# A change to a kernel

A Trainium2 kernel in raw Bass. Each change is traced through the code before it is run; then its result is given, and at the end why.

## The inputs

From the reference program:

~~~python
D_MODEL = 1024
BATCH = 1
SEQ = 2048
DEPTH = 1
DEC_BATCH = 8
DEC_SEQ = 8
PAST_LEN = 16384
PAGE_SIZE = 128
D_MIX = D_MODEL
D_A = D_MIX // 2
D_B = D_MIX - D_A
HEAD_DIM_A = 128
N_HEADS_A = D_A // HEAD_DIM_A
CHUNK = 128
SSM_GROUP = 16
N_SSM_GROUPS = D_B // SSM_GROUP
SSM_STATE = 64
N_EXPERT_GROUPS = 4
EXPERTS_PER_GROUP = 8
N_EXPERTS = N_EXPERT_GROUPS * EXPERTS_PER_GROUP
TOP_K_INNER = 2
D_EXPERT = D_MODEL // 4
EXPERT_BLOCK = 128
EPS = 1e-6
kernel_name = 'hymba_gmlp_s5_hmoe_step'
~~~

The reference program's inputs, by name, type and shape:

~~~text
x_prompt: float32 [1, 2048, 1024]
x_sample: float32 [8, 8, 1024]
state_ssm_re: float32 [1, 8, 32, 64]
state_ssm_im: float32 [1, 8, 32, 64]
c_prompt: float32 [1, 1024]
c_sample: float32 [8, 1024]
w_ada: float32 [1, 1024, 6144]
b_ada: float32 [1, 6144]
g_norm1: float32 [1, 1024]
g_norm2: float32 [1, 1024]
w_in: float32 [1, 1024, 1536]
ln_g: float32 [1, 4, 128]
ln_b: float32 [1, 4, 128]
w_s: float32 [1, 4, 128, 128]
b_s: float32 [1, 4, 128]
lam_re: float32 [1, 32, 64]
lam_im: float32 [1, 32, 64]
log_dt: float32 [1, 32]
ssm_b_re: float32 [1, 32, 64, 16]
ssm_b_im: float32 [1, 32, 64, 16]
ssm_c_re: float32 [1, 32, 16, 64]
ssm_c_im: float32 [1, 32, 16, 64]
ssm_d: float32 [1, 32, 16]
w_glu: float32 [1, 512, 512]
b_glu: float32 [1, 512]
w_out: float32 [1, 1024, 1024]
w_group: float32 [1, 1024, 4]
b_group: float32 [1, 4]
w_expert: float32 [1, 1024, 32]
b_expert: float32 [1, 32]
w1: float32 [1, 32, 1024, 256]
w3: float32 [1, 32, 1024, 256]
w2: float32 [1, 32, 256, 1024]
g_final: float32 [1024]
~~~

## The kernel

This version passes the check below. Parts that the changes do not touch are left out, as marked.

~~~python
from contextlib import ExitStack
import numpy as np
import concourse.bass as bass
from concourse import mybir
F32 = mybir.dt.float32
F32R = mybir.dt.float32r
I32 = mybir.dt.int32
U32 = mybir.dt.uint32
ACT = mybir.ActivationFunctionType
ALU = mybir.AluOpType
AX = mybir.AxisListType
ds = bass.ds
P = 128
D = 1024
KD = D // P
SEQ = 2048
NSEQ = 8
DSEQ = 8
TP = SEQ // P
NS = NSEQ * DSEQ
NT = TP + 1
TOK = SEQ + NS
DA = 512
# ... lines 24 to 26 left out
GC = 16
ST = 64
PAIRS = G // 2
Q = 8
NCH = SEQ // Q
# ... lines 32 to 34 left out
NE = EG * EPG
DE = 256
# ... lines 37 to 50 left out
        self.x_prompt = t["x_prompt"]
# ... lines 52 to 57 left out
        self.b_ada = t["b_ada"]
        self.g_norm1 = t["g_norm1"]
        self.g_norm2 = t["g_norm2"]
        self.w_in = t["w_in"]
        self.ln_g = t["ln_g"]
        self.ln_b = t["ln_b"]
        self.w_s = t["w_s"]
# ... lines 65 to 68 left out
        self.ssm_b_re = t["ssm_b_re"]
        self.ssm_b_im = t["ssm_b_im"]
# ... lines 71 to 95 left out
        self.sb, self.psum, self.sem = sb, psum, sem
class Steps:
    def __init__(self, eng, sem, done=0):
        self.eng, self.sem, self.done, self.count = eng, sem, done, 0
    def did(self, ins):
        ins.then_inc(self.sem, 1)
        self.done = self.done + 1
        self.count += 1
    def link(self, ins):
        self.did(ins)
        self.eng.wait_ge(self.sem, self.done)
# ... lines 107 to 110 left out
def fan(ap, shape):
    return ap.unsqueeze(len(shape) - 1).to_broadcast(shape)
def build(nc, a, o):
    ctx = ExitStack()
    with ctx:
        ctx.enter_context(nc.allow_non_contiguous_dma(reason="small parameter loads"))
        def sb(stack, name, shape, dt=F32):
            return stack.enter_context(nc.sbuf_tensor(name, shape, dt))
        def psum(stack, name, shape):
            return stack.enter_context(nc.psum_tensor(name, shape, F32))
        def sem(name):
            t = names.enter_context(nc.semaphore(name))
            used.append(t)
            return t
        def dram(name, shape, dt=F32):
            return nc.dram_tensor(name, shape, dt, kind="Internal").ap()
        S = Shared(sb, psum, sem)
        S.ada_d = dram("ada_rows", (9, 6 * D))
        S.kpad_d = dram("toeplitz_rows", (GC, G, 2 * P))
        S.a_d = dram("gmlp_rows", (TOK, DA))
        S.s_d = dram("s5_in_rows", (TOK, DA))
        S.y_d = dram("s5_out_rows", (SEQ, DA))
        S.ys_d = dram("s5_out_sample", (G * NSEQ, P))
        S.h2_d = dram("moe_in_rows", (TOK, D))
        S.x2_d = dram("x2_rows", (TOK, D))
        S.rot_d = dram("rotations", (P, PAIRS, 2, NCH))
        S.yb_d = dram("expert_rows", (NBLK * P, D))
        S.ident = sb(ctx, "ident", [P, P])
# ... lines 139 to 146 stand in the diff
            del used[:]
            s5(nc, S, a, o)
        spent.close()
        spent, names = names, ExitStack()
        S.spent = range(used[0].num, used[-1].num + 1)
        assert [t.num for t in used] == list(S.spent)
        S.raw = sb(ctx, "expert_raw", [P, 2, 3, KD * DE])
        S.w_in = [[sem(f"w{t}_loaded{q}") for q in range(2)] for t in ("1", "3", "2")]
        S.slot_d = dram("slot_tokens", (NE * CAP, P), I32)
        S.eid = sb(ctx, "expert_ids", [P, NT, 2])
        S.slotf = sb(ctx, "slots", [P, NT, 2])
        S.gdiff = sb(ctx, "group_diffs", [P, NT, EG])
        S.ediff = sb(ctx, "expert_diffs", [P, NT])
        S.count = sb(ctx, "picked_so_far", [P, 2, NE])
        S.ones = sb(ctx, "ones", [P, P])
        S.e32 = sb(ctx, "e32", [P, NE])
        mixout(nc, S, a)
        spent.close()
        S.dest = sb(ctx, "dest", [P, NT, 2], I32)
        S.gates = sb(ctx, "gates", [P, NT, 2])
        S.slot_tok = sb(ctx, "slot_tok", [P, COLS], I32)
        S.n_blocks = sb(ctx, "n_blocks", [1, 1], I32)
        S.block_run = sb(ctx, "block_run", [1, COLS], I32)
        S.block_split = sb(ctx, "block_split", [1, COLS], I32)
        S.block_next = sb(ctx, "block_next", [1, COLS], I32)
# ... lines 172 to 175 left out
def tables(S, stack):
    sb = S.sb
    S.m_re = sb(stack, "m_re", [P, PAIRS, 9, GC])
    S.m_im = sb(stack, "m_im", [P, PAIRS, 9, GC])
    S.wx = sb(stack, "wx", [P, PAIRS, 2, P])
    S.decay = sb(stack, "decay", [P, PAIRS])
    S.a8_re = sb(stack, "a8_re", [P, PAIRS])
    S.a8_im = sb(stack, "a8_im", [P, PAIRS])
    S.na8_im = sb(stack, "na8_im", [P, PAIRS])
    S.ws = sb(stack, "ws", [P, HEADS, P])
# ... lines 186 to 203 stand in the diff
        dt = sb(st, "dt", [PAIRS, 2])
        lam_dt = sb(st, "lam_dt", [PAIRS, 2, P])
        tmp = [sb(st, f"tmp{i}", [P, PAIRS]) for i in range(8)]
# ... lines 207 to 210 left out
        b_in = sb(st, "b_in", [P, 2, PAIRS, GC])
        bb = sb(st, "bb", [P, 2, PAIRS, GC])
        c_in = sb(st, "c_in", [P, 2, 2, P])
        cc = sb(st, "cc", [P, 2, PAIRS, GC])
        big1 = sb(st, "big1", [P, PAIRS, 9, GC])
        big2 = sb(st, "big2", [P, PAIRS, 9, GC])
# ... lines 217 to 223 stand in the diff
        ws_in = sb(st, "ws_in", [P, HEADS, P])
        vk = sb(st, "vk", [P, G, P])
        v = [vk[:, 0:PAIRS, :].rearrange("p a (s h) -> p a s h", s=Q),
             vk[:, PAIRS:G, :].rearrange("p a (s h) -> p a s h", s=Q)]
        rot = sb(st, "rot_all", [P, PAIRS, 2, NCH])
# ... lines 229 to 234 stand in the diff
        ws_cp, ws_mask, ws_blk = sem("ws_copied"), sem("ws_masked"), sem("ws_blocks")
        ada_free = sem("ada_bank_free")
        act_s, pe_s, dve_s, ada_mm, rows_ok, rows_out = (sem("setup_act"), sem("setup_pe"), sem("setup_dve"), sem("ada_mm"), sem("ada_rows_ready"), sem("ada_rows_stored"))
        k_ok, k_out, chan = sem("k0_ready"), sem("k0_stored"), sem("dve_chain")
        w_view = a.w_ada[0].rearrange("(k p) n -> p k n", p=P)
        with nc.Block() as block:
            @block.sync
            def _(sp):
                def load_ada(n):
                    sp.dma_start(wada[:, n % WB, :, :], w_view[:, :, n * 512:(n + 1) * 512]).then_inc(w_s[n % WB], 16)
                sp.dma_start(c9[0:1, :], a.c_prompt).then_inc(c_in_s, 16)
                sp.dma_start(c9[1:9, :], a.c_sample).then_inc(c_in_s, 16)
# ... lines 247 to 268 stand in the diff
                    r = slice(q * DSEQ, (q + 1) * DSEQ)
# ... lines 270 to 289 stand in the diff
                                           base=0, pattern=[[-1, P]], channel_multiplier=1))
                pool.memset(zero[:, :], 0.0).then_inc(z_k0, 1)
# ... lines 292 to 298 left out
                def imag_step(n):
                    if n == 1:
                        pool.wait_ge(powers_ok, 1)
                        pool.wait_ge(act_s, 8)
                        im.did(pool.tensor_tensor(m_im, fan(pw_im[:, :, :], s9), cc[:, 0, :, :].unsqueeze(2).to_broadcast(s9), ALU.mult))
                    if n == 2:
                        im.link(pool.tensor_tensor(t9, fan(pw_re[:, :, :], s9), cc[:, 1, :, :].unsqueeze(2).to_broadcast(s9), ALU.mult))
                    if n == 3:
# ... lines 307 to 323 stand in the diff
                act.wait_ge(c_in_s, 32)
                st_ = Steps(act, act_s)
# ... lines 326 to 333 left out
                for i, t in enumerate((a.ssm_c_re, a.ssm_c_im)):
# ... lines 335 to 339 left out
                for i in range(2):
                    act.wait_ge(pe_s, 3 + i)
                    st_.did(act.activation(cc[:, i, :, :].rearrange("p a o -> p (a o)"), pm[:, i, 256:512], ACT.Copy))
# ... lines 343 to 365 stand in the diff
                pe.wait_ge(id_steps, 2)
                pe.wait_ge(act_s, 1)
                for k in range(KD):
                    last = pe.transpose(pm[:, 0, k * 9:(k + 1) * 9], sc9[:, k * P:(k + 1) * P], ident[0:9, 0:9])
                ps.did(last)
                pe.wait_ge(chan, 5)
                for i in range(4):
# ... lines 373 to 391 stand in the diff
                    for h in range(2):
                        last = pe.transpose(pm[:, i, 256 + h * P:256 + (h + 1) * P], c_in[:, i, h, :], ident[:, :])
                    ps.did(last)
                pe.wait_ge(small, 16 * N_SMALL)
# ... lines 396 to 402 stand in the diff
                        pe.wait_ge(act_s, 8)
                    if n >= 2:
                        pe.wait_ge(act_s, 9 + n - 2)
                    for q in range(4):
# ... lines 407 to 412 stand in the diff
                    if n >= 2:
                        pe.wait_ge(act_s, 15 + n)
                    for q in range(4):
                        g = 8 * (n // 2) + 2 * q + n % 2
                        r = slice((g % 2) * ST, (g % 2) * ST + ST)
                        for i, m in enumerate((S.m_re, S.m_im)):
                            last = pe.matmul(pm[0:GC, 2 + n % 2, q * P:(q + 1) * P], bb[r, i, g // 2, :],
# ... lines 420 to 426 stand in the diff
                dv = Steps(dve, dve_s)
                def tt(out, x, y, op):
                    ch.link(dve.tensor_tensor(out, x, y, op))
                def cmul(o_re, o_im, x_re, x_im, y_re, y_im, t, shape=None):
                    ch.did(dve.tensor_tensor(o_re, x_re, y_re, ALU.mult))
                    ch.did(dve.tensor_tensor(o_im, x_re, y_im, ALU.mult))
                    tt(t, x_im, y_im, ALU.mult)
# ... lines 434 to 441 stand in the diff
                    for g in range(2):
                        half = slice(g * ST, (g + 1) * ST)
# ... lines 444 to 446 left out
                dv.did(dve.tensor_copy(T[0], pm[:, 1, 2 * PAIRS:3 * PAIRS]))
                ch.did(dve.tensor_copy(lr[:, :], pm[:, 1, 0:PAIRS]))
                ch.did(dve.tensor_copy(li[:, :], pm[:, 1, PAIRS:2 * PAIRS]))
                ch.link(dve.tensor_copy(T[1], pm[:, 1, 3 * PAIRS:4 * PAIRS]))
                ch.link(dve.tensor_scalar(T[5], T[1], 1.0 / TWO_PI, MAGIC, ALU.mult, ALU.add))
                ch.link(dve.tensor_scalar(T[5], T[5], MAGIC, None, ALU.subtract))
                for part in (PI_HI, PI_MID):
                    ch.link(dve.scalar_tensor_tensor(out=T[1], in0=T[5], scalar=-part, in1=T[1], op0=ALU.mult, op1=ALU.add))
# ... lines 455 to 487 left out
                dve.wait_ge(small, 16 * N_SMALL)
                cmul(bb[:, 0, :, :], bb[:, 1, :, :], fan(T[2], s3), fan(T[6], s3), b_in[:, 0, :, :], b_in[:, 1, :, :], t256)
# ... lines 490 to 521 left out
                while n < NCH:
                    if n == NCH // 4:
                        dve.wait_ge(act_s, 24)
                        dve.tensor_tensor(k0[:, :, 0:GC], k0[:, :, 0:GC], dtmp[:, :, :], ALU.add).then_inc(k_ok, 1)
                    if n == NCH // 2:
                        dve.sem_inc(rot_ok, 1)
# ... lines 528 to 531 left out
                    if 2 * n < NCH:
                        cmul(u, w, x, y, x, y, T[2])
                    n, i = 2 * n, i + 1
                dve.sem_inc(rot_ok, 1)
# ... lines 536 to 540 left out
        last = pe.matmul(out, left(1, k), right(0, k), start=False, stop=k == n - 1)
    return last
def prompt_loop(eng, first, body, after=None):
    for b in range(2):
        body(first + b, (first + b) // 2, (first + b) % 2)
    with eng.Fori(1, 7) as j:
        if after is not None:
            after(j)
        for b in range(2):
            t = first + b
# ... lines 551 to 556 left out
        c.link(eng.scalar_tensor_tensor(out=x, in0=y, scalar=y, in1=t, op0=ALU.mult, op1=ALU.mult))
        c.link(eng.scalar_tensor_tensor(out=y, in0=x, scalar=1.5, in1=y, op0=ALU.add, op1=ALU.mult))
# ... lines 559 to 564 left out
        c.link(eng.scalar_tensor_tensor(out=t, in0=t, scalar=-0.5, in1=x, op0=ALU.mult, op1=ALU.mult))
        c.link(eng.scalar_tensor_tensor(out=y, in0=t, scalar=1.5, in1=y, op0=ALU.add, op1=ALU.mult))
INVS = 2 + 3 * 3
# ... lines 568 to 584 stand in the diff
        v = sb(st, "v", [P, DA])
        u = sb(st, "u", [P, DA])
        a_row = sb(st, "a_row", [P, DA])
        s_row = sb(st, "s_row", [P, DA])
# ... lines 589 to 592 left out
        pV = S.psum(st, "ps_v", [P, 512])
        pU = S.psum(st, "ps_u", [P, 512])
        pS = S.psum(st, "ps_s", [P, 512])
# ... lines 596 to 610 stand in the diff
            return slice(n % RAW * KD // RAW, (n % RAW + 1) * KD // RAW)
        def cols(n):
            c = (1, 0, 2)[n // RAW]
            return slice(c * DA, (c + 1) * DA)
        def rows_of(i):
            return NS if isinstance(i, int) and i == TP else P
        def dr(t, i):
            return t[TP * P:TOK, :] if isinstance(i, int) and i == TP else t[ds(i * P, P), :]
# ... lines 619 to 635 stand in the diff
                    sp.dma_start(dr(S.s_d, i), s_row[0:r, :]).then_inc(s_out, 16)
                    sp.wait_ge(a_ok, i + 1)
                    sp.dma_start(dr(S.a_d, i), a_row[0:r, :]).then_inc(a_out, 16)
                def step(i, n, b):
                    sp.wait_ge(hT_mm, i + 1)
                    sp.dma_start(x[:, b, :], x_rows[ds((i + 2) * P, P), :]).then_inc(x_in[b], 16)
# ... lines 642 to 644 left out
                sp.dma_start(x[0:NS, 0, :], samp_rows).then_inc(x_in[0], 16)
                sp.wait_ge(h_ok, TP)
                for k, t in enumerate((gain, shift)):
                    for q in range(NSEQ):
                        sp.dma_start(t[q * DSEQ:(q + 1) * DSEQ, :],
                                     S.ada_d[1 + q:2 + q, (1 - k) * D:(2 - k) * D].to_broadcast([DSEQ, D])).then_inc(mod_samp, 16)
# ... lines 651 to 659 left out
            def _(pool):
                def shift_h(i, n, b):
                    r = rows_of(i)
                    pool.wait_ge(xn_ok, i + 1)
                    pool.tensor_tensor(x[0:r, b, :], x[0:r, b, :], shift[0:r, :], ALU.add).then_inc(h_ok, 1)
                def affine_v(i):
                    r = rows_of(i)
                    pool.wait_ge(vhat_ok, i + 1)
                    pool.tensor_tensor(v[0:r, :], v[0:r, :], lng[0:r, :], ALU.mult).then_inc(vn_ok, 1)
                    pool.wait_ge(vn_ok, 2 * i + 1)
                    pool.tensor_tensor(v[0:r, :], v[0:r, :], lnb[0:r, :], ALU.add).then_inc(vn_ok, 1)
                pool.wait_ge(mod_in, 32)
                shift_h(0, 0, 0)
                shift_h(1, 0, 1)
                pool.wait_ge(ln_in, 32)
                def step(i, n, b):
                    affine_v(i)
                    if not (isinstance(i, int) and i + 2 > TP):
# ... lines 678 to 682 left out
            def _(act):
                def square(i, n, b):
                    r = rows_of(i)
                    act.wait_ge(x_in[b], 16 * n + 16)
                    act.wait_ge(xn_ok, i)
                    act.activation(junk[0:r, :], x[0:r, b, :], ACT.Square, accum_out=ssq[0:r, b:b + 1]).then_inc(ssq_ok, 1)
                def evac(i, n, b):
                    r = rows_of(i)
                    act.wait_ge(hT_mm, i + 1)
                    for h in range(2):
                        act.activation(hT_hi[:, b, 4 * h:4 * h + 4, 0:r],
                                       pT[:, h, :].rearrange("p (k t) -> p k t", k=4)[:, :, 0:r], ACT.Copy).then_inc(hT_a, 1)
                def step(i, n, b):
# ... lines 696 to 713 left out
                    act.activation(s_row[0:r, :], pS[0:r, :], ACT.Copy).then_inc(s_ok, 1)
                square(0, 0, 0)
                for n in range(3 * RAW):
                    act.wait_ge(win_in[n % RAW], 16 * (n // RAW + 1))
                    act.activation(win_hi[:, part_k(n), cols(n)], raw[:, n % RAW, :, :], ACT.Copy).then_inc(win_h, 1)
# ... lines 719 to 726 left out
            def _(pe):
# ... lines 728 to 741 left out
                def step(i, n, b):
# ... lines 743 to 745 left out
                    if isinstance(i, int) and i == 0:
                        pe.wait_ge(win_l, RAW)
# ... lines 748 to 750 left out
                    if isinstance(i, int) and i == 0:
                        pe.wait_ge(win_l, 2 * RAW)
                    project(pU, i, b, 0, u_ok, u_mm)
                    if isinstance(i, int) and i == 0:
                        pe.wait_ge(win_l, 3 * RAW)
# ... lines 756 to 768 left out
            def _(dve):
                c = Steps(dve, ch)
                def scale_x(i, n, b):
# ... lines 772 to 774 left out
                    dve.scalar_tensor_tensor(out=x[0:r, b, :], in0=x[0:r, b, :], scalar=rstd[0:r, 0:1],
                                             in1=gain[0:r, :], op0=ALU.mult, op1=ALU.mult).then_inc(xn_ok, 1)
# ... lines 777 to 783 left out
                def step(i, n, b):
# ... lines 785 to 797 left out
                    if not (isinstance(i, int) and i + 2 > TP):
                        if isinstance(i, int) and i + 2 == TP:
                            dve.wait_ge(mod_samp, 16 * 2 * NSEQ)
# ... lines 801 to 810 left out
                dve.wait_ge(mod_in, 32)
                scale_x(0, 0, 0)
                for n in range(3 * RAW):
                    dve.wait_ge(win_h, n + 1)
                    dve.tensor_tensor(win_lo[:, part_k(n), cols(n)], raw[:, n % RAW, :, :],
                                      win_hi[:, part_k(n), cols(n)].bitcast(F32), ALU.subtract).then_inc(win_l, 1)
# ... lines 817 to 825 left out
def s5(nc, S, a, o):
    with ExitStack() as st:
        sb, sem = S.sb, S.sem
        rows = sb(st, "chunk_rows", [P, 2, Q, DA])
# ... lines 830 to 841 left out
        rot = sb(st, "rot", [P, 2, 4, NCH])
# ... lines 843 to 850 left out
        x_mm, x_free, scan_ok, h_ok, ch, ph = sem("state_mm"), sem("state_free"), sem("scan_ready"), sem("state_ready"), sem("dve_chain2"), sem("pool_chain2")
# ... lines 852 to 863 left out
        def regroup(eng, t, half):
# ... lines 865 to 871 left out
            if half == 0:
                eng.activation(dst, src, ACT.Copy).then_inc(perm_a, 1)
            else:
                eng.tensor_copy(dst, src).then_inc(perm_d, 1)
        with nc.Block() as block:
            @block.sync
            def _(sp):
                for t in range(2):
                    sp.dma_start(rows[:, t, :, :], s_rows[chunk[t]:chunk[t] + P, :, :]).then_inc(rows_in[t], 16)
                for i, x in enumerate((a.state_ssm_re, a.state_ssm_im)):
                    sp.dma_start(h0_in[:, i, :], x[0].rearrange("q (a g) p -> (q a) (g p)", g=2)).then_inc(h0_l, 16)
                sp.dma_start(rows_samp[:, :, :], s_rows[NCH:CH, :, :]).then_inc(rows_in[2], 16)
                for k in range(4):
                    sp.dma_start(turn[:, k, :, :], S.rot_d[:, k, :, :]).then_inc(turn_in[k], 16)
                for s in range(Q):
                    sp.dma_start(toep[s * GC:(s + 1) * GC, :, :], S.kpad_d[:, :, P - s * GC:2 * P - s * GC]).then_inc(toep_in, 16)
                for k in range(4, PAIRS):
                    sp.wait_ge(h_ok, 2 * (k - 3))
                    sp.dma_start(turn[:, k % 4, :, :], S.rot_d[:, k, :, :]).then_inc(turn_in[k % 4], 16)
                for half in range(2):
                    cs = slice(half * DA // 2, (half + 1) * DA // 2)
                    for t in range(2):
                        sp.wait_ge(r_ok, 8 * half + 7 + t)
                        sp.dma_start(y_rows[chunk[t]:chunk[t] + P, :, cs], rows[:, t, :, cs]).then_inc(y_out, 16)
# ... lines 896 to 975 left out
            def _(act):
                for n in range(0, 24, 2):
# ... lines 978 to 982 left out
                    act.activation(uT[:, 4 * m:4 * m + 4, at[t]:at[t] + w],
                                   pB[:, 0, :].rearrange("p (g c) -> p g c", g=4)[:, :, 0:w], ACT.Copy).then_inc(u_a, 1)
                def rows_back(m):
                    for t in range(2):
                        act.wait_ge(t_mm, 2 * m + t + 1)
                        act.activation(rows[:, t, :, 4 * GC * m:4 * GC * (m + 1)].rearrange("p s (q o) -> p q s o", q=4),
                                       pB[:, 2 + t, :].rearrange("p (q s o) -> p q s o", q=4, s=Q), ACT.Copy).then_inc(r_ok, 1)
# ... lines 990 to 996 left out
                act.activation(yT_samp[:, :].rearrange("p (g c) -> p g c", g=G), uT[:, :, 0:NSEQ], ACT.Copy).then_inc(y_ok, 1)
                rows_back(PAIRS // 2 - 1)
                for i in range(2):
                    act.wait_ge(t_mm, PAIRS + i + 1)
                    act.activation(y_samp[:, i, :], pB[:, i, 0:P], ACT.Copy).then_inc(r_ok, 1)
            @block.vector
            def _(dve):
# ... lines 1004 to 1019 left out
                def pair(k, b, q, j):
# ... lines 1021 to 1034 left out
                    for i in range(2):
                        dve.tensor_tensor_scan(scan[:, b, i, :], col(S.decay, k).to_broadcast([P, NCH]),
                                               rot[:, b, 2 * i, :], 0.0, ALU.mult, ALU.add).then_inc(scan_ok, 1)
# ... lines 1038 to 1085 left out
def mixout(nc, S, a):
    with ExitStack() as st:
        sb, sem = S.sb, S.sem
# ... lines 1089 to 1096 left out
        gain = sb(st, "gain2", [P, D])
        shift = sb(st, "shift2", [P, D])
# ... lines 1099 to 1104 left out
        first = sb(st, "first_slot", [P, NE])
# ... lines 1106 to 1115 left out
        rk = sb(st, "ranks", [P, 2, NE])
# ... lines 1117 to 1139 left out
        NPART = 2 + KD
        mod_in, mod_s, w_in, w_h, w_l = sem("mod2_loaded"), sem("mod2_sample_loaded"), [sem(f"weights_loaded{i}") for i in range(NPART)], sem("weights_hi"), sem("weights_lo")
        a_in, x_in = [sem("cat_loaded0"), sem("cat_loaded1")], [sem("x2_in0"), sem("x2_in1")]
        yT_mm, yT_a, yT_d, z_mm, z_ok, sg_ok, b_ok = sem("yT_mm"), sem("yT_hi_ready"), sem("yT_lo_ready"), sem("z_mm"), sem("z_ok"), sem("sigmoid_ok"), sem("y_gated")
        c_mm, c_a, c_d, o_mm, mul_ok, x2_ok = sem("catT_mm"), sem("catT_hi_ready"), sem("catT_lo_ready"), sem("out_mm"), sem("gated"), sem("x2_ready")
        sq_ok, xs_ok, h2_ok, h_mm, h_a, h_d, l_mm, l_ok, h2_out, ch = (sem("ssq2_ready"), sem("x2_scaled"), sem("h2_ready"), sem("h2T_mm"), sem("h2T_act"), sem("h2T_dve"), sem("logit_mm"), sem("logits_ready"), sem("h2_stored"), sem("dve_chain3"))
# ... lines 1146 to 1151 left out
        def part(t_glu, t_out, n):
            return t_glu[:, 2 * n:2 * n + 2, :] if n < 2 else t_out[:, n - 2, :]
        def raw_part(n):
            raw = S.raw[:, n // 6, n % 6 // 2, n % 2 * D:(n % 2 + 1) * D]
# ... lines 1156 to 1165 left out
        with nc.Block() as block:
            @block.sync
            def _(sp):
                def load_cat(i, b):
# ... lines 1170 to 1175 left out
                    else:
                        sp.dma_start(cat[0:r, b, DA:D], dr(S.y_d, i)).then_inc(a_in[b], 16)
                    sp.dma_start(cat[0:r, b, 0:DA], dr(S.a_d, i)).then_inc(a_in[b], 16)
                def load_x(i, b):
                    x = a.x_sample.rearrange("b t d -> (b t) d") if rows_of(i) == NS else a.x_prompt[0, ds(i * P, P), :]
                    sp.dma_start(x2[0:rows_of(i), b, :], x).then_inc(x_in[b], 16)
                load_cat(0, 0)
                for n in range(NPART):
                    sp.dma_start(raw_part(n), part(w_glu, w_out, n)).then_inc(w_in[n], 16)
                    if n == 1:
                        sp.dma_start(bglu[:, :], a.b_glu.to_broadcast([P, DA])).then_inc(bglu_in, 16)
                        load_cat(1, 1)
                for t, c in ((gate, 2), (gain, 4), (shift, 3)):
                    sp.dma_start(t[:, :], S.ada_d[0:1, c * D:(c + 1) * D].to_broadcast([P, D])).then_inc(mod_in, 16)
# ... lines 1190 to 1192 left out
                sp.dma_start(br[:, 0:EG], a.b_group.to_broadcast([P, EG])).then_inc(router_in, 16)
                sp.dma_start(br[:, EG:NR], a.b_expert.to_broadcast([P, NE])).then_inc(router_in, 16)
# ... lines 1195 to 1214 left out
                for t, c in ((gate_s, 2), (gain_s, 4), (shift_s, 3)):
                    for q in range(NSEQ):
                        sp.dma_start(t[q * DSEQ:(q + 1) * DSEQ, :],
                                     S.ada_d[1 + q:2 + q, c * D:(c + 1) * D].to_broadcast([DSEQ, D])).then_inc(mod_s, 16)
# ... lines 1219 to 1229 left out
            def _(pe):
# ... lines 1231 to 1251 left out
                def project(i, b, c):
# ... lines 1253 to 1256 left out
                    cols = slice(c * DA, (c + 1) * DA)
                    split_matmul(pe, pM[0:r, c, :], lambda t, k: (catT_hi, catT_lo)[t][:, k, 0:r],
                                 lambda t, k: (wout_hi, wout_lo)[t][:, k, cols], KD).then_inc(o_mm, 1)
# ... lines 1260 to 1278 left out
                def step(i, n, b):
                    first, last = isinstance(i, int) and i == 0, isinstance(i, int) and i == TP
# ... lines 1281 to 1316 left out
            def _(act):
                def evac_y(i, b):
                    r = rows_of(i)
                    act.wait_ge(yT_mm, i + 1)
                    act.activation(yT_hi[:, :, 0:r], pY[:, :].rearrange("p (k t) -> p k t", k=4)[:, :, 0:r], ACT.Copy).then_inc(yT_a, 1)
# ... lines 1322 to 1325 left out
                def evac(i, b):
                    r = rows_of(i)
                    act.wait_ge(c_mm, i + 1)
                    for h in range(2):
                        act.activation(catT_hi[:, 4 * h:4 * h + 4, 0:r],
                                       pC[:, h, :].rearrange("p (k t) -> p k t", k=4)[:, :, 0:r], ACT.Copy).then_inc(c_a, 1)
                def evac_h(i):
# ... lines 1333 to 1335 left out
                    act.activation(h2T[:, 0:4, 0:r], pH[:, 0, :].rearrange("p (k t) -> p k t", k=4)[:, :, 0:r],
                                   ACT.Copy).then_inc(h_a, 1)
                def step(i, n, b):
                    first, last = isinstance(i, int) and i == 0, isinstance(i, int) and i == TP
# ... lines 1340 to 1351 left out
                for n in range(NPART):
                    act.wait_ge(w_in[n], 16)
                    act.activation(part(wglu_hi, wout_hi, n), raw_part(n), ACT.Copy).then_inc(w_h, 1)
# ... lines 1355 to 1360 left out
            def _(pool):
                def gate_y(i, n, b):
                    r = rows_of(i)
                    pool.wait_ge(sg_ok, i + 1)
                    pool.tensor_tensor(cat[0:r, b, DA:D], cat[0:r, b, DA:D], z[0:r, :], ALU.mult).then_inc(b_ok, 1)
                def residual(i, n, b, c):
                    r = rows_of(i)
                    if c == 0:
                        pool.wait_ge(x_in[b], 16 * n + 16)
# ... lines 1370 to 1372 left out
                def step(i, n, b):
# ... lines 1374 to 1385 left out
                    pool.tensor_tensor(h2[0:r, :], h2[0:r, :], (shift_s if last else shift)[0:r, :], ALU.add).then_inc(h2_ok, 1)
# ... lines 1387 to 1433 left out
            def _(dve):
                c = Steps(dve, ch)
                def gated(i, h):
# ... lines 1437 to 1442 left out
                    dve.tensor_tensor(mixed[0:r, h, :], pM[0:r, h, :], g[0:r, h * DA:(h + 1) * DA], ALU.mult).then_inc(mul_ok, 1)
# ... lines 1444 to 1505 left out
                def ranks(p, n):
                    dve.wait_ge(rk_mm, p + 1)
                    dve.tensor_tensor(rk[:, 0:n, :], pZ[:, 2 * NE:(2 + n) * NE].rearrange("p (t e) -> p t e", t=n),
                                      first[:, :].unsqueeze(1).to_broadcast([P, n, NE]), ALU.add).then_inc(rk_ok, 1)
# ... lines 1510 to 1524 left out
                def step(i, n, b):
                    r = rows_of(i)
                    first, last = isinstance(i, int) and i == 0, isinstance(i, int) and i == TP
# ... lines 1528 to 1567 left out
                dve.wait_ge(mod_in, 16 * 3)
# ... lines 1569 to 1591 left out
def load_run(sp, S, weights, run, q, n):
    view, k = weights[n]
    sp.dma_start(S.raw[:, q, n, :].rearrange("p (k n) -> p k n", k=k),
                 view[ds(run, 1), :, :, :].rearrange("o p k n -> p (o k) n")).then_inc(S.w_in[n][q], 16)
def route(nc, S, a):
    with ExitStack() as st:
        sb, sem = S.sb, S.sem
# ... lines 1599 to 1603 left out
        cols = sb(st, "r_cols", [P, 2])
# ... lines 1605 to 1617 left out
        const_ok, ch, cnt_mm, cols_ok, row_mm, rows_ok = sem("const_ready"), sem("dve_chain4"), sem("counts_mm"), sem("run_column"), sem("run_row"), sem("rows_ready")
        slots_in, slots_ok, slots_mm, exp_ok = sem("slots_loaded"), sem("slots_float"), sem("slots_turned"), sem("exp_ready")
        ident = S.ident
        with nc.Block() as block:
# ... lines 1622 to 1625 left out
            def _(pool):
# ... lines 1627 to 1630 left out
                pool.wait_ge(rows_ok, 1)
# ... lines 1632 to 1638 left out
            def _(pe):
                pe.matmul(pc[:, 0:NE], S.ones[:, :], S.count[:, 0, :], start=True, stop=True).then_inc(cnt_mm, 1)
                pe.wait_ge(cols_ok, 1)
                pe.matmul(pr[0:1, 0:P], cols[:, 0:1], ident[:, :], start=True, stop=True).then_inc(row_mm, 1)
# ... lines 1643 to 1645 left out
            def _(dve):
# ... lines 1647 to 1660 left out
                dve.tensor_reduce(cols[:, 0:1], ge[:, :], AX.X, ALU.add).then_inc(cols_ok, 1)
# ... lines 1662 to 1666 left out
                dve.tensor_tensor(row_no[:, :], cols[:, 1:2], part_no[:, :], ALU.add).then_inc(rows_ok, 1)
# ... lines 1668 to 1700 left out
def experts(nc, S, a):
    with ExitStack() as st:
        sb, sem = S.sb, S.sem
# ... lines 1704 to 1722 left out
        raw, w_in, weights = S.raw, S.w_in, expert_weights(a)
# ... lines 1724 to 1748 left out
        def raw_piece(run, n, m, k):
            cols = slice(m * KD * DE // 2, (m + 1) * KD * DE // 2)
# ... lines 1751 to 1948 left out
def final(nc, S, a, o):
    with ExitStack() as st:
        sb, sem = S.sb, S.sem
        NB = 6
# ... lines 1953 to 1962 left out
        mod_in, one_ok, two_ok, mul_ok, x_ok, sq_ok, o_ok, ch = (sem(n) for n in (
            "mod3_loaded", "first_scaled", "rows_added", "rows_gated", "x3_ready", "ssq3_ready", "out_ready", "dve_chain5"))
        samp_in, pool_seen = sem("mod3_sample_loaded"), sem("pool_waits3")
        x_in, y_in, o_out = ([sem(f"{n}{i}") for i in range(NB)] for n in ("x2_loaded", "rows_gathered", "out_stored"))
# ... lines 1967 to 1973 left out
        with nc.Block() as block:
            @block.sync
            def _(sp):
                def load(i, b):
                    rows = S.x2_d[TP * P:TOK, :] if rows_of(i) == NS else S.x2_d[ds(i * P, P), :]
# ... lines 1979 to 2107 left out
~~~

## The check

Each version is built for the chip and then run in the instruction-level simulator with its race detector on. The run must end, and the outputs must be finite and agree with the reference within bounds. A version can fail by a data race, a semaphore race, a deadlock, NaN or inf, wrong values, a read of memory that it has not written, or a refusal by the build. The simulator fills memory that was never written with NaN and refuses most reads of bytes that still belong to an earlier tile.

## Change 1, to the kernel above

~~~diff
--- before.py
+++ after.py
@@ -139,8 +139,10 @@
         names, used = ExitStack(), []
         with ExitStack() as early:
             tables(S, early)
-            setup(nc, S, a)
-            mixin(nc, S, a, o)
+            with ExitStack() as front:
+                first_rows(S, front)
+                setup(nc, S, a)
+                mixin(nc, S, a, o)
             spent, names = names, ExitStack()
             S.spent = range(used[0].num, used[-1].num + 1)
             assert [t.num for t in used] == list(S.spent)
@@ -186,18 +188,36 @@
     S.ws_samp = sb(stack, "ws_samp", [NS, HEADS, NS])
     S.bs = sb(stack, "bs", [P, HEADS])
     S.bs_samp = sb(stack, "bs_samp", [NS, HEADS])
+WIN_RAW = 4
+def first_rows(S, stack):
+    sb, sem = S.sb, S.sem
+    S.win_raw = sb(stack, "win_raw", [P, WIN_RAW, KD // WIN_RAW, DA])
+    S.x = sb(stack, "x", [P, 2, D])
+    S.gain = sb(stack, "gain1", [P, D])
+    S.shift = sb(stack, "shift1", [P, D])
+    S.lng = sb(stack, "lng", [P, DA])
+    S.lnb = sb(stack, "lnb", [P, DA])
+    S.ln_in, S.mod_in = sem("ln_loaded"), sem("mod1_loaded")
+    S.win_in, S.x_in = [sem(f"win_loaded{i}") for i in range(WIN_RAW)], [sem("x_loaded0"), sem("x_loaded1")]
+def load_win(sp, S, a, n):
+    k = slice(n % WIN_RAW * KD // WIN_RAW, (n % WIN_RAW + 1) * KD // WIN_RAW)
+    c = (1, 0, 2)[n // WIN_RAW]
+    sp.dma_start(S.win_raw[:, n % WIN_RAW, :, :],
+                 a.w_in[0].rearrange("(k p) n -> p k n", p=P)[:, k, c * DA:(c + 1) * DA]).then_inc(S.win_in[n % WIN_RAW], 16)
 def setup(nc, S, a):
     with ExitStack() as st:
         sb, sem = S.sb, S.sem
         NW = 12
         WB = 2
+        MT = 32
+        CT = P // MT
         c9 = sb(st, "c9", [9, D])
         sc9 = c9
-        rows = sb(st, "rows", [9, 6 * D])
-        cT = sb(st, "cT", [P, KD, 9])
+        rows = sb(st, "rows", [P, NW, P])
+        cT = sb(st, "cT", [P, KD, MT])
         wada = sb(st, "wada", [P, WB, KD, 512])
-        ada = sb(st, "ada_part", [9, WB, 512])
-        g12 = sb(st, "g12", [9, 2, D])
+        ada = sb(st, "ada_part", [P, WB, P])
+        g12 = sb(st, "g12", [P, 2, 2, P])
         lam = sb(st, "lam", [PAIRS, 2, P])
         lr = sb(st, "lr", [P, PAIRS])
         li = sb(st, "li", [P, PAIRS])
@@ -217,7 +237,7 @@
         zero = sb(st, "zero", [GC, P])
         dd = sb(st, "dd", [GC, G])
         dtmp = sb(st, "dtmp", [GC, G, GC])
-        ada_used = sem("ada_part_used")
+        ada_used, z_rows, z_c, rows_out2 = sem("ada_part_used"), sem("z_rows"), sem("z_c"), sem("ada_rows_stored2")
         powers_ok, pool_m = sem("powers_ready"), sem("pool_m")
         lam_in, ssm_c_in = sem("lam_loaded"), sem("ssm_c_loaded")
         rot_ok, rot_out = sem("rot_ready"), sem("rot_stored")
@@ -229,6 +249,10 @@
         k0 = vk[0:GC, :, :]
         pm = S.psum(st, "ps_misc", [P, 4, 512])
         pa = S.psum(st, "ps_ada", [P, WB, 512])
+        def quad(j, r=9):
+            return slice(j * MT, j * MT + r)
+        def by_quad(t):
+            return t.rearrange("m (n j c) -> m n j c", j=CT, c=P)
         ident = S.ident
         id_steps, z_k0, z_ws = sem("id_steps"), sem("z_k0"), sem("z_ws")
         c_in_s, small, w_s, bada_s = sem("c_loaded"), sem("small_loaded"), [sem(f"wada_loaded{i}") for i in range(WB)], sem("bada_loaded")
@@ -247,22 +271,29 @@
                 sp.dma_start(lam[:, 0, :], a.lam_re[0].rearrange("(a g) p -> a (g p)", g=2)).then_inc(lam_in, 16)
                 sp.dma_start(lam[:, 1, :], a.lam_im[0].rearrange("(a g) p -> a (g p)", g=2)).then_inc(lam_in, 16)
                 sp.dma_start(dt[:, :], a.log_dt[0:1, :].rearrange("o (a g) -> (o a) g", g=2)).then_inc(lam_in, 16)
+                for i, t in enumerate((a.ssm_b_re, a.ssm_b_im)):
+                    sp.dma_start(b_in[:, i, :, :], t[0].rearrange("(a g) p h -> (g p) a h", g=2)).then_inc(small, 16)
                 for n in range(WB):
                     load_ada(n)
-                for i, t in enumerate((a.ssm_b_re, a.ssm_b_im)):
-                    sp.dma_start(b_in[:, i, :, :], t[0].rearrange("(a g) p h -> (g p) a h", g=2)).then_inc(small, 16)
+                sp.wait_ge(z_rows, 2)
+                for j in range(CT):
+                    sp.dma_start(rows[quad(j), :, :], by_quad(a.b_ada)[:, :, j, :].to_broadcast([9, NW, P])).then_inc(bada_s, 16)
                 sp.dma_start(dd[:, :], a.ssm_d[0].rearrange("g h -> h g")).then_inc(small, 16)
                 sp.dma_start(ws_in[:, :, :], a.w_s[0].rearrange("h t s -> t h s")).then_inc(small, 16)
                 sp.dma_start(S.bs[:, :], a.b_s[0].rearrange("h t -> t h")).then_inc(small, 16)
                 for q in range(NSEQ):
                     sp.dma_start(S.bs_samp[q * DSEQ:(q + 1) * DSEQ, :],
                                  a.b_s[0].rearrange("h t -> t h")[0:DSEQ, :]).then_inc(small, 16)
-                sp.dma_start(rows[:, :], a.b_ada.to_broadcast([9, 6 * D])).then_inc(bada_s, 16)
-                sp.dma_start(g12[:, 0, :], a.g_norm1.to_broadcast([9, D])).then_inc(bada_s, 16)
-                sp.dma_start(g12[:, 1, :], a.g_norm2.to_broadcast([9, D])).then_inc(bada_s, 16)
+                for i, t in enumerate((a.g_norm1, a.g_norm2)):
+                    for j in range(CT):
+                        sp.dma_start(g12[quad(j), i, :, :], by_quad(t)[:, :, j, :].to_broadcast([9, 2, P])).then_inc(bada_s, 16)
                 for n in range(WB, NW):
                     sp.wait_ge(ada_mm, n - WB + 1)
                     load_ada(n)
+                    if n == 7:
+                        sp.wait_ge(rows_ok, 8)
+                        for j in range(CT):
+                            sp.dma_start(by_quad(S.ada_d)[:, 0:4, j, :], rows[quad(j), 0:4, :]).then_inc(rows_out, 16)
                 sp.wait_ge(ws_mask, 1)
                 sp.wait_ge(z_ws, 1)
                 for q in range(NSEQ):
@@ -270,20 +301,23 @@
                     sp.dma_start(S.ws_samp[r, :, r], S.ws[0:DSEQ, :, 0:DSEQ]).then_inc(ws_blk, 16)
                 sp.wait_ge(z_k0, 1)
                 sp.dma_start(S.kpad_d[:, :, 0:P], zero[:, :].unsqueeze(1).to_broadcast([GC, G, P])).then_inc(k_out, 16)
-                sp.wait_ge(k_ok, 1)
-                sp.dma_start(S.kpad_d[:, :, P:2 * P], k0).then_inc(k_out, 16)
-                sp.wait_ge(rot_ok, 1)
-                sp.dma_start(S.rot_d[:, :, :, 0:NCH // 2], rot[:, :, :, 0:NCH // 2]).then_inc(rot_out, 16)
-                sp.wait_ge(rows_ok, NW + 8)
-                sp.dma_start(S.ada_d, rows[:, :]).then_inc(rows_out, 16)
-                sp.wait_ge(rot_ok, 2)
-                sp.dma_start(S.rot_d[:, :, :, NCH // 2:NCH], rot[:, :, :, NCH // 2:NCH]).then_inc(rot_out, 16)
+                sp.wait_ge(rows_out, 16 * CT)
+                sp.dma_start(S.x[:, 0, :], a.x_prompt[0][0:P, :]).then_inc(S.x_in[0], 16)
+                sp.dma_start(S.gain[:, :], S.ada_d[0:1, D:2 * D].to_broadcast([P, D])).then_inc(S.mod_in, 16)
+                sp.dma_start(S.shift[:, :], S.ada_d[0:1, 0:D].to_broadcast([P, D])).then_inc(S.mod_in, 16)
+                for n in range(WIN_RAW):
+                    load_win(sp, S, a, n)
+                sp.dma_start(S.x[:, 1, :], a.x_prompt[0][P:2 * P, :]).then_inc(S.x_in[1], 16)
+                sp.dma_start(S.lng[:, :], a.ln_g.rearrange("o h d -> o (h d)").to_broadcast([P, DA])).then_inc(S.ln_in, 16)
+                sp.dma_start(S.lnb[:, :], a.ln_b.rearrange("o h d -> o (h d)").to_broadcast([P, DA])).then_inc(S.ln_in, 16)
                 sp.wait_ge(ws_blk, 16 * NSEQ)
                 sp.wait_ge(k_out, 32)
                 sp.wait_ge(rot_out, 32)
-                sp.wait_ge(rows_out, 16)
+                sp.wait_ge(rows_out2, 16 * CT)
             @block.gpsimd
             def _(pool):
+                pool.memset(rows[:, :, :], 0.0).then_inc(z_rows, 1)
+                pool.memset(g12[:, :, :, :], 0.0).then_inc(z_rows, 1)
                 ids = Steps(pool, id_steps)
                 ids.link(pool.memset(ident[:, :], 0.0))
                 ids.did(pool.affine_select(out=ident[:, :], in_=ident[:, :], compare_op=ALU.not_equal, fill=1.0,
@@ -307,17 +341,17 @@
                         im.link(pool.tensor_tensor(m_im, m_im, t9, ALU.add))
                     if n == 4:
                         im.did(pool.tensor_scalar(m_im, m_im, -1.0, None, ALU.mult))
-                pool.wait_ge(bada_s, 48)
+                pool.wait_ge(bada_s, 16 * 3 * CT)
                 rk = Steps(pool, rows_ok)
                 pool.sem_inc(ada_used, WB)
                 for n in range(NW):
-                    part = rows[:, n * 512:(n + 1) * 512]
+                    part = rows[:, n, :]
                     pool.wait_ge(ada_free, WB + n + 1)
                     rk.link(pool.tensor_tensor(part, part, ada[:, n % WB, :], ALU.add))
                     pool.sem_inc(ada_used, 1)
                     if n // 2 in (1, 4):
                         rk.link(pool.tensor_scalar(part, part, 1.0, None, ALU.add))
-                        rk.did(pool.tensor_tensor(part, part, g12[:, n // 6, n % 2 * 512:(n % 2 + 1) * 512], ALU.mult))
+                        rk.did(pool.tensor_tensor(part, part, g12[:, n // 6, n % 2, :], ALU.mult))
                     imag_step(n)
             @block.scalar
             def _(act):
@@ -343,23 +377,31 @@
                 act.wait_ge(pe_s, 5)
                 act.activation(S.ws[:, :, :].rearrange("p h t -> p (h t)"), pm[:, 2, :], ACT.Copy).then_inc(ws_cp, 1)
                 act.sem_inc(ada_free, WB)
-                def evac_ada(j):
-                    for b in range(WB):
-                        act.wait_ge(ada_mm, WB * j + b + 1)
-                        act.wait_ge(ada_used, WB * j + b + 1)
-                        act.activation(ada[:, b, :], pa[0:9, b, :], ACT.Copy).then_inc(ada_free, 1)
-                with act.Fori(0, 4) as j:
-                    evac_ada(j)
+                def evac_ada(first, end):
+                    for n in range(first, end):
+                        act.wait_ge(ada_mm, n + 1)
+                        act.wait_ge(ada_used, n + 1)
+                        act.activation(ada[:, n % WB, :], pa[:, n % WB, 0:P], ACT.Copy).then_inc(ada_free, 1)
+                evac_ada(0, 7)
                 for n in range(8):
                     act.wait_ge(pe_s, 6 + n)
                     st_.did(act.activation(
                         S.wx[:, 2 * n:2 * n + 2, :, :].rearrange("p a r s -> p (a r s)"), pm[:, n % 2, :], ACT.Copy))
+                evac_ada(7, 9)
                 for n in range(8):
                     act.wait_ge(pe_s, 14 + n)
                     st_.did(act.activation(k0[:, 8 * (n // 2) + n % 2:8 * (n // 2) + 8:2, :],
                                            pm[0:GC, 2 + n % 2, :].rearrange("h (g k) -> h g k", g=4), ACT.Copy))
-                with act.Fori(4, NW // WB) as j:
-                    evac_ada(j)
+                evac_ada(9, NW)
+                act.wait_ge(k_ok, 1)
+                act.dma_start(S.kpad_d[:, :, P:2 * P], k0).then_inc(k_out, 16)
+                act.wait_ge(rows_ok, NW + 8)
+                for j in range(CT):
+                    act.dma_start(by_quad(S.ada_d)[:, 4:NW, j, :], rows[quad(j), 4:NW, :]).then_inc(rows_out2, 16)
+                act.wait_ge(rot_ok, 1)
+                act.dma_start(S.rot_d[:, :, :, 0:NCH // 2], rot[:, :, :, 0:NCH // 2]).then_inc(rot_out, 16)
+                act.wait_ge(rot_ok, 2)
+                act.dma_start(S.rot_d[:, :, :, NCH // 2:NCH], rot[:, :, :, NCH // 2:NCH]).then_inc(rot_out, 16)
             @block.tensor
             def _(pe):
                 ps = Steps(pe, pe_s)
@@ -373,19 +415,18 @@
                     last = pe.transpose(pm[:, 1, i * PAIRS:(i + 1) * PAIRS], (lam, lam_dt)[i // 2][:, i % 2, :],
                                         ident[0:PAIRS, 0:PAIRS])
                 ps.did(last)
-                def ada_chunk(j, b):
-                    pe.wait_ge(w_s[b], 16 * j + 16)
-                    if not isinstance(j, int):
-                        pe.wait_ge(ada_free, WB * j + b + 1)
-                    for k in range(KD):
-                        last = pe.matmul(pa[0:9, b, :], cT[:, k, :], wada[:, b, k, :], start=k == 0, stop=k == KD - 1)
-                    last.then_inc(ada_mm, 1)
                 def ada_chunks(first, end):
-                    with pe.Fori(first, end) as j:
-                        for b in range(WB):
-                            ada_chunk(j, b)
-                for b in range(WB):
-                    ada_chunk(0, b)
+                    for n in range(first, end):
+                        b = n % WB
+                        pe.wait_ge(w_s[b], 16 * (n // WB) + 16)
+                        if n >= WB:
+                            pe.wait_ge(ada_free, n + 1)
+                        for k in range(KD):
+                            for j in range(CT):
+                                last = pe.matmul(pa[quad(j, MT), b, 0:P], cT[:, k, :], wada[:, b, k, j * P:(j + 1) * P],
+                                                 start=k == 0, stop=k == KD - 1)
+                        last.then_inc(ada_mm, 1)
+                ada_chunks(0, 2)
                 pe.wait_ge(ssm_c_in, 16 * 32)
                 pe.wait_ge(chan, 8)
                 for i in range(2):
@@ -396,7 +437,7 @@
                 for h in range(HEADS):
                     last = pe.transpose(pm[:, 2, h * P:(h + 1) * P], ws_in[:, h, :], ident[:, :])
                 ps.did(last)
-                ada_chunks(1, 4)
+                ada_chunks(2, 7)
                 for n in range(8):
                     if n == 0:
                         pe.wait_ge(dve_s, 4)
@@ -407,6 +448,7 @@
                         last = pe.transpose(pm[:, n % 2, q * P:(q + 1) * P],
                                             v[q % 2][:, 2 * n + q // 2, :, :].rearrange("p s h -> p (s h)"), ident[:, :])
                     ps.did(last)
+                ada_chunks(7, 9)
                 pe.wait_ge(dve_s, 5)
                 pe.wait_ge(pool_m, 4)
                 for n in range(8):
@@ -420,7 +462,7 @@
                                              m[r, g // 2, 0:Q, :].rearrange("p k o -> p (k o)"),
                                              start=i == 0, stop=i == 1)
                     ps.did(last)
-                ada_chunks(4, NW // WB)
+                ada_chunks(9, NW)
             @block.vector
             def _(dve):
                 ch = Steps(dve, chan)
@@ -434,8 +476,10 @@
                     tt(o_re, o_re, t, ALU.subtract)
                     tt(t, x_im, y_re, ALU.mult)
                     tt(o_im, o_im, t, ALU.add)
+                dve.memset(cT[:, :, :], 0.0).then_inc(z_c, 1)
+                dve.wait_ge(z_c, 1)
                 dve.wait_ge(pe_s, 1)
-                ch.link(dve.tensor_copy(cT[:, :, :].rearrange("p k n -> p (k n)"), pm[:, 0, 0:9 * KD]))
+                ch.link(dve.tensor_copy(cT[:, :, 0:9], pm[:, 0, 0:9 * KD].rearrange("p (k n) -> p k n", k=KD)))
                 dve.wait_ge(lam_in, 48)
                 dve.wait_ge(act_s, 2)
                 for i in range(2):
@@ -568,17 +612,12 @@
 def mixin(nc, S, a, o):
     with ExitStack() as st:
         sb, sem = S.sb, S.sem
-        RAW = 4
+        RAW = WIN_RAW
         win_hi = sb(st, "win_hi", [P, KD, 3 * DA], F32R)
         win_lo = sb(st, "win_lo", [P, KD, 3 * DA], F32R)
-        raw = sb(st, "win_raw", [P, RAW, KD // RAW, DA])
-        x = sb(st, "x", [P, 2, D])
+        raw, x, gain, shift, lng, lnb = S.win_raw, S.x, S.gain, S.shift, S.lng, S.lnb
         hT_hi = sb(st, "hT_hi", [P, 2, KD, P], F32R)
         hT_lo = sb(st, "hT_lo", [P, 2, KD, P], F32R)
-        gain = sb(st, "gain1", [P, D])
-        shift = sb(st, "shift1", [P, D])
-        lng = sb(st, "lng", [P, DA])
-        lnb = sb(st, "lnb", [P, DA])
         junk2 = sb(st, "junk2", [P, DA])
         ssq = sb(st, "ssq1", [P, 2])
         rstd = sb(st, "rstd1", [P, 2])
@@ -596,15 +635,13 @@
         pM = S.psum(st, "ps_mix", [P, 512])
         junk = S.psum(st, "ps_squares", [P, 2 * 512])
         ident = S.ident
-        ln_in = sem("ln_loaded")
-        mod_in, mod_samp, win_in = sem("mod1_loaded"), sem("mod1_sample_loaded"), [sem(f"win_loaded{i}") for i in range(RAW)]
+        ln_in, mod_in, win_in, mod_samp = S.ln_in, S.mod_in, S.win_in, sem("mod1_sample_loaded")
         win_h, win_l = sem("win_hi_ready"), sem("win_lo_ready")
-        x_in = [sem("x_loaded0"), sem("x_loaded1")]
+        x_in = S.x_in
         ssq_ok, ch, h_ok, hT_mm, hT_a, hT_d = sem("ssq1_ready"), sem("dve_chain1"), sem("h_ready"), sem("hT_transposed"), sem("hT_evac_act"), sem("hT_evac_dve")
         v_mm, v_ok, cen_ok, var_ok, vhat_ok, vn_ok = sem("v_mm"), sem("v_gelu"), sem("v_centred"), sem("v_var"), sem("v_scaled"), sem("v_normed")
         u_mm, u_ok, s_mm, s_ok, m_mm, a_ok = sem("u_mm"), sem("u_gelu"), sem("s_mm"), sem("s_copied"), sem("mix_mm"), sem("a_ready")
         xn_ok, s_out, a_out, v_out = sem("x_scaled"), sem("s_stored"), sem("a_stored"), sem("v_stored")
-        w_view = a.w_in[0].rearrange("(k p) n -> p k n", p=P)
         x_rows = a.x_prompt[0]
         samp_rows = a.x_sample.rearrange("b t d -> (b t) d")
         def part_k(n):
@@ -619,17 +656,9 @@
         with nc.Block() as block:
             @block.sync
             def _(sp):
-                sp.dma_start(x[:, 0, :], x_rows[0:P, :]).then_inc(x_in[0], 16)
-                sp.dma_start(gain[:, :], S.ada_d[0:1, D:2 * D].to_broadcast([P, D])).then_inc(mod_in, 16)
-                sp.dma_start(shift[:, :], S.ada_d[0:1, 0:D].to_broadcast([P, D])).then_inc(mod_in, 16)
-                for n in range(3 * RAW):
-                    if n == RAW:
-                        sp.dma_start(x[:, 1, :], x_rows[P:2 * P, :]).then_inc(x_in[1], 16)
-                        sp.dma_start(lng[:, :], a.ln_g.rearrange("o h d -> o (h d)").to_broadcast([P, DA])).then_inc(ln_in, 16)
-                        sp.dma_start(lnb[:, :], a.ln_b.rearrange("o h d -> o (h d)").to_broadcast([P, DA])).then_inc(ln_in, 16)
-                    if n >= RAW:
-                        sp.wait_ge(win_l, n - RAW + 1)
-                    sp.dma_start(raw[:, n % RAW, :, :], w_view[:, part_k(n), cols(n)]).then_inc(win_in[n % RAW], 16)
+                for n in range(RAW, 3 * RAW):
+                    sp.wait_ge(win_l, n - RAW + 1)
+                    load_win(sp, S, a, n)
                 def stores(i, n, b):
                     r = rows_of(i)
                     sp.wait_ge(s_ok, i + 1)
~~~

### Trace

1. Hunks in order.
- build: `first_rows(S, front)` runs before setup and mixin, on a stack that outlives both.
- `first_rows`, `load_win`: win_raw, x, gain1, shift1, lng, lnb and semaphores ln_in, mod_in, win_in[4], x_in[2] move out of mixin.
- setup tiles: rows [128,12,128], cT [128,8,32], ada [128,2,128], g12 [128,2,2,128]; new semaphores z_rows, z_c, rows_out2; helpers quad, by_quad.
- sync queue: b_in loads earlier; bias and gain by quadrant; first rows store at n == 7; mixin's first loads at the end.
- gpsimd: two memsets, bada_s target 192, new part indices.
- scalar: evacuations unrolled as 0-6, 7-8, 9-11; four groups of DMA stores move here.
- tensor: chunks as four column tiles, split 0-1, 2-6, 7-8, 9-11.
- vector: memset of cT, strided copy into it.
- mixin: aliases, and sync loads only parts 4 to 11.

2. Layout. Does each quadrant hold the right columns? Chunk n covers columns 512n to 512n+511. Tile j multiplies `wada[:, b, k, j * P:(j + 1) * P]` into partitions 32j to 32j+31, so rows[32j+m, n, c] is ada[m, 512n+128j+c]. `by_quad` splits "(n j c)" with j=4, c=128, giving n=12 for b_ada and ada_d and n=2 for the norms. Gains apply at n//2 in (1, 4): n=2,3 use g12 index 0 and n=8,9 index 1, half n%2. All addresses agree.

3. PSUM. Four accumulation groups are open at once in one bank: k is outer and j inner, each with `start=k == 0`. Can one start clear another's bits? The Trainium skill's PSUM page states that the zero region is the bank times the 32-partition quadrants written, and that groups in different quadrants are independent. Each tile writes exactly one quadrant (M=32). Its TensorE page allows column tiles at 0/32/64/96 and fixes them by the output's start partition. 128 fp32 columns fit the bank. Only column tiles differ, since K=128 throughout, so the row-tile collision does not arise.

4. Unwritten bytes. Columns 9 to 31 of cT are zeroed by `dve.memset(cT[:, :, :], 0.0).then_inc(z_c, 1)` and the wait on z_c before the copy of 0:9; the tensor engine waits for chan 5, later than the linked copy. All 128 partitions of pa therefore get values, and ada is full. rows and g12 are zeroed on gpsimd; sync waits `z_rows, 2` before loading the nine rows. The loads are 4 + 2*4 = 12 DMAs, 192 = `16 * 3 * CT`, before the first add.

5. Evacuation semaphores. act adds 2 to ada_free, and evacuation n makes it n+3. Chunk n waits for n+1, so evacuation n-2 is complete: chunk 2 needs 3, chunk 6 needs 7 (evacuation 4), chunk 11 needs 12 (evacuation 9). gpsimd waits for n+3, its own chunk. ada_used starts at 2; evacuation n needs n+1, hence add n-2 finished through `rk.link`. Both buffers are guarded. w_s targets: chunk 7 waits 64 on w_s[1], after loads 1, 3, 5, 7. Load n waits ada_mm n-1, which covers chunk n-2, so a slot is not reused early.

6. Does the new stop at n == 7 lock? After load 7 sync waits rows_ok 8. Increments: n=0 gives 1, n=1 gives 2, n=2 gives 5, n=3 gives 8; exactly the multiply of n=3. This needs evacuation 3 and imag_step 1 and 2. imag_step(1) needs powers_ok and act_s 8; act_s 8 precedes the evacuations, as tensor's own count (wx copies are 9 to 16) shows. Loads 0 to 6 are already issued. Nothing there needs load 8. The lines producing powers_ok are left out.

7. Remaining order by hand. act evacuates 0-6; tensor finishes chunks 2-6 and turns the eight wx groups, act copies them (pe_s 6 to 13). tensor runs chunks 7, 8: chunk 8 needs load 8, after rows_ok 8 and ada_mm 7, and ada_free 9, evacuation 6. act evacuates 7, 8 with ada_used 9 from add 6. tensor then waits pool_m 4, reached after n=4. k0 products wait act_s 17 to 22, produced by act's copies 17 to 24. Chunks 9-11 follow on both sides. vector's wait on act_s 24 follows k0, not the later chunks. No cycle appears.

8. Moved stores. k0 goes out on scalar after k_ok 1, rows 4:12 after rows_ok 20 (12 + 8), the rotations after rot_ok 1 and 2. Who keeps their sources alive? sync ends with k_out 32, rot_out 32 and rows_out2 64, and it waited rows_out 64 earlier; setup's tiles cannot be freed under these transfers. The removed rows_out wait of 16 is replaced by both.

9. Early gain and shift. They read ada_d row 0, columns 0 to 2047, n=0..3, all four quadrants, after `sp.wait_ge(rows_out, 16 * CT)`. The unfinished second store touches columns 2048 on: disjoint. Could rows_ok 8 come from an n=4 increment? n=3's multiply is the eighth and n=4's add the ninth; the Trainium skill's PSUM page calls the GpSimd queue strict FIFO, and an instruction increments on completion by all cores, with each core serving the same partitions in order. The eighth is therefore the multiply's.

10. Across blocks. x, gain, shift, lng, lnb and parts 0-3 may still be in flight when setup ends. Their tiles live on `front`, and mixin's first uses wait: x_in 16, mod_in 32, ln_in 32, win_in 16. Parts 4 on keep `sp.wait_ge(win_l, n - RAW + 1)`, which follows both readers of a slot. A slot's second load follows consumption of the first, so win_in 32 has one meaning. Semaphores are entered through the same `names`, so `used` stays consecutive.

11. Space during setup. Front: 16384+8192+4096+4096+2048+2048 = 36864. Tables: 9216*2+16384+256+2048+1024+32 = 38176. Setup printed: c9 4096, rows 6144, cT 1024, wada 32768, ada 1024, g12 2048, lam 1024, lr and li 128, dt 8, lam_dt 1024, tmp 512, b_in, bb, c_in, cc 8192, big1 and big2 18432, zero 512, dd 128, dtmp 2048, ws_in 2048, vk 16384, rot 32768 = 130312. With ident 512: 205864, against about 208 KiB. That leaves about 7,000 for lines 207 to 210, which are left out. The names used (such as pw_re, pw_im at 16*9*4 = 576 each) suggest about 2 to 3 KiB; this cannot be settled on the print.

12. Names. `w_view` leaves mixin; its one printed use goes with it. `part_k` and `cols` remain for act and vector. `load_win` slices k as 2*(n%4) to 2*(n%4)+2 and column groups 1, 0, 2, as `cols` does.

13. Weighing. No race, cycle or unwritten read follows from the printed lines. The riskiest new access is the early read of ada_d into gain and shift, closed by `sp.wait_ge(rows_out, 16 * CT)`. The residual risks are the tight space total and builder treatment of fp32 column tiles. The forecast is a pass.

Verdict before the run: it passes the check (chance of passing: 80 in 100).

### Result

The version passed the check.

## Why change 1 passed

A near version failed with a semaphore race:

~~~text
SemaphoreRace: Activation (I-342) increments semaphore 134:ada_rows_stored from 64 to 80 and is not ordered after SP (I-123)'s wait for it >= 64, which can be met by SP (I-98) (incremented it to 16), SP (I-99) (incremented it to 32), SP (I-100) (incremented it to 48), SP (I-101) (incremented it to 64) and also by SP (I-99) (incremented it to 32), SP (I-100) (incremented it to 48), SP (I-101) (incremented it to 64) and this update: on hardware the wait may pass after either.
~~~

From that version to this one:

~~~diff
--- before.py
+++ after.py
@@ -238,5 +238,5 @@
         dd = sb(st, "dd", [GC, G])
         dtmp = sb(st, "dtmp", [GC, G, GC])
-        ada_used, z_rows, z_c = sem("ada_part_used"), sem("z_rows"), sem("z_c")
+        ada_used, z_rows, z_c, rows_out2 = sem("ada_part_used"), sem("z_rows"), sem("z_c"), sem("ada_rows_stored2")
         powers_ok, pool_m = sem("powers_ready"), sem("pool_m")
         lam_in, ssm_c_in = sem("lam_loaded"), sem("ssm_c_loaded")
@@ -314,5 +314,5 @@
                 sp.wait_ge(k_out, 32)
                 sp.wait_ge(rot_out, 32)
-                sp.wait_ge(rows_out, 16 * 2 * CT)
+                sp.wait_ge(rows_out2, 16 * CT)
             @block.gpsimd
             def _(pool):
@@ -398,5 +398,5 @@
                 act.wait_ge(rows_ok, NW + 8)
                 for j in range(CT):
-                    act.dma_start(by_quad(S.ada_d)[:, 4:NW, j, :], rows[quad(j), 4:NW, :]).then_inc(rows_out, 16)
+                    act.dma_start(by_quad(S.ada_d)[:, 4:NW, j, :], rows[quad(j), 4:NW, :]).then_inc(rows_out2, 16)
                 act.wait_ge(rot_ok, 1)
                 act.dma_start(S.rot_d[:, :, :, 0:NCH // 2], rot[:, :, :, 0:NCH // 2]).then_inc(rot_out, 16)
~~~

The easiest place to break was the early read of `S.ada_d`. SP stores the first four chunks with four DMAs of 16 each on `rows_out`, waits for `16 * CT` = 64, then loads `S.gain` and `S.shift` from the stored rows. Meanwhile Activation stores chunks 4 to 11 once `rows_ok` reaches `NW + 8` = 20, and nothing orders that after SP's wait or after the four increments it counts. What keeps it right is the separate semaphore: Activation's four stores do `.then_inc(rows_out2, 16)`, so only SP's four stores can make `rows_out` reach 64.

The near version put both groups on `rows_out` and ended with a wait for `16 * 2 * CT` = 128. The message names Activation I-342 raising `ada_rows_stored` from 64 to 80, unordered after SP I-123's wait for 64. That wait could be met by I-98 to I-101, or by I-99 to I-101 plus this update, without I-98.

The deciding rule, that an update not ordered after a wait must not be able to stand in for one the wait is meant for, comes from the message. The Trainium skill's DMA page agrees: two DMAs in flight sharing one semaphore can let a wait pass before the earlier one lands. The final waits, `rot_out` 32 and `rows_out2` 64, each take their full total.

The trace in hindsight. The forecast was right. Step 9 decided it: the early reads follow `sp.wait_ge(rows_out, 16 * CT)`, and the second store covers columns 2048 on. Its gap is that it tests the bytes but not who may increment `rows_out`; step 8 counts `rows_out2` 64 only as protection for the source tiles. The separate semaphore, the point the near version failed on, is never given as a reason. Steps 6 and 11 rested on left-out lines: the producer of `powers_ok`, and about 7,000 bytes for tiles not printed. The pass settles that the space suffices and that the build accepts the fp32 column tiles. It does not show how the column tiles run on a chip.

To carry over. When a DMA store is split into two groups issued from different queues and one group is waited for early, check that no unordered DMA of the other group increments the semaphore of that early wait, even if the two groups write disjoint bytes.
